# A change to a kernel

A Trainium2 kernel in Tile for eight cores. Each change is traced through the code before it is run; then its result is given, and at the end why.

## The inputs

From the reference program:

~~~python
D_MODEL = 2048
BATCH = 1
SEQ = 256
DEPTH = 2
N_MIXERS = 2
N_HGRN_LAYERS = (DEPTH + N_MIXERS - 1) // N_MIXERS
N_NSA_LAYERS = DEPTH // N_MIXERS
RMS_EPS = 1e-6
HGRN_HEAD_DIM = 128
HGRN_HEADS = D_MODEL // HGRN_HEAD_DIM
HGRN_WIDTH = HGRN_HEADS * HGRN_HEAD_DIM
HGRN_CHUNK = 64
NSA_HEAD_DIM = 128
NSA_HEADS = D_MODEL // NSA_HEAD_DIM
NSA_KV_GROUPS = 4
NSA_HPG = NSA_HEADS // NSA_KV_GROUPS
NSA_WIDTH = NSA_HEADS * NSA_HEAD_DIM
NSA_KV_WIDTH = NSA_KV_GROUPS * NSA_HEAD_DIM
N_BRANCH = 3
CMP_BLOCK = 32
CMP_STRIDE = 16
SEL_BLOCK = 64
N_SELECT = 16
WINDOW = 512
PHI_HIDDEN = 128
Q_BLOCK = 32
NSA_PROJ_SIZES = (NSA_WIDTH,) + (NSA_KV_WIDTH,) * 6 + (NSA_HEADS * N_BRANCH, NSA_WIDTH)
NSA_PROJ = sum(NSA_PROJ_SIZES)
NUM_BUCKETS = 32
MAX_DISTANCE = 128
NEG_INF = -1e30
FORCE_SCORE = 1e9
kernel_name = "hybrid_hgrn2_nsa_interleaved"
_first_inputs = setup_float32
_narrow_inputs = setup_float32
~~~

The reference program's inputs, by name, type and shape, before any split over the cores:

~~~text
x: bfloat16 [1, 256, 2048]
norm_gains: bfloat16 [2, 2048]
final_gain: bfloat16 [2048]
rel_bias: bfloat16 [32, 16]
hgrn_lb: bfloat16 [3, 2048]
hgrn_w_in: bfloat16 [1, 2048, 8192]
hgrn_head_gain: bfloat16 [1, 128]
hgrn_w_out: bfloat16 [1, 2048, 2048]
nsa_w_in: bfloat16 [1, 2048, 7216]
nsa_pe_k: bfloat16 [1, 32, 128]
nsa_pe_v: bfloat16 [1, 32, 128]
nsa_phi_k_w1: bfloat16 [1, 4096, 128]
nsa_phi_k_b1: bfloat16 [1, 128]
nsa_phi_k_w2: bfloat16 [1, 128, 128]
nsa_phi_v_w1: bfloat16 [1, 4096, 128]
nsa_phi_v_b1: bfloat16 [1, 128]
nsa_phi_v_w2: bfloat16 [1, 128, 128]
nsa_w_out: bfloat16 [1, 2048, 2048]
~~~

## The kernel

This version passes the check below. Parts that the changes do not touch are left out, as marked.

~~~python
import math
from contextlib import ExitStack
import ml_dtypes
import numpy as np
import concourse.bass as bass
from concourse import mybir
BF = mybir.dt.bfloat16
F32 = mybir.dt.float32
I32 = mybir.dt.int32
ALU = mybir.AluOpType
ACTF = mybir.ActivationFunctionType
AX = mybir.AxisListType
ET = mybir.EngineType
GROUPS = [list(range(8))]
ALL = ("core_a", "core_b", "hbm")
NEG = -1e30
def input_shard_spec():
    return {
        "hgrn_w_out": (None, None, ALL),
        "nsa_w_out": (None, None, ALL),
    }
def _bucket(d):
    d = np.maximum(d, 0)
    f = np.maximum(d, 1).astype(np.float32) / np.float32(16)
    large = 16 + (np.log(f).astype(np.float32) / np.float32(math.log(8.0)) * np.float32(16)).astype(np.int32)
    large = np.minimum(large, 31)
    return np.where(d < 16, d, large)
def _onehot():
    oh = np.zeros((33, 512), dtype=np.float32)
    d = 255 - np.arange(512)
    b = _bucket(d)
    for w in range(512):
        oh[b[w] if d[w] >= 0 else 32, w] = 1.0
    return oh.astype(ml_dtypes.bfloat16)
def _consts():
    p = np.arange(128)[:, None]
    f = np.arange(128)[None, :]
    c = np.concatenate([p == f, p <= f, p + f == 127], axis=1).astype(np.float32)
    return c.astype(ml_dtypes.bfloat16)
def kernel(tc, ins, outs):
    nc = tc.nc
    out = outs[0]
    V, S, G, T, SY = nc.vector, nc.scalar, nc.gpsimd, nc.tensor, nc.sync
    x_d = ins["x"][0]
    wi1 = ins["hgrn_w_in"][0]
    wo1 = ins["hgrn_w_out"][0]
    wi2 = ins["nsa_w_in"][0]
    wo2 = ins["nsa_w_out"][0]
    ohd = nc.inline_tensor(_onehot(), name="konehot")
    kcd = nc.inline_tensor(_consts(), name="kconst")
    skew = nc.dram_tensor("skew", [2, 512], BF)
    def sync_dep(a, b, why):
        tc.add_manual_dep(
            a.ins, b.ins.name, mybir.DependencyInfo(mybir.DependencyClass.Sync, mybir.DependencyReason.DATA), reason=why
        )
    with ExitStack() as es:
        cp = es.enter_context(tc.tile_pool(name="consts", bufs=1))
        wk = es.enter_context(tc.tile_pool(name="work", bufs=1))
        ps = es.enter_context(tc.psum_pool(name="ps", bufs=8))
        es.enter_context(tc.manual_schedule(engines={ET.PE, ET.DVE, ET.Activation, ET.SP}))
        def pt(dtype=F32):
            return ps.tile([128, 512 if dtype == F32 else 1024], dtype, tag="b", name="pb")
        def wt(shape, dtype, name, tag=None, bufs=None):
            if tag is None:
                return wk.tile(shape, dtype, name=name)
            return wk.tile(shape, dtype, tag=tag, bufs=bufs, name=name)
        def w8(name):
            return wt([128, 16, 256], BF, name, "w8", 7)
        kc = cp.tile([128, 384], BF, name="kc")
        ident = kc[:, 0:128]
# ... lines 71 to 73 left out
        rowsA = cp.tile([16, 128], BF, name="rowsA")
        rowsL = cp.tile([32, 128], BF, name="rowsL")
        V.memset(rowsL[:], 0.0)
        x3 = x_d.rearrange("(i p) c -> p i c", p=128)
        def load_x(c, eng=S):
            eng.dma_start(out=xr[:, :, c * 512 : (c + 1) * 512], in_=x3[:, :, c * 512 : (c + 1) * 512])
        SY.dma_start(out=kc[:, 0:128], in_=kcd[:, 0:128])
        load_x(0)
        pid = SY.partition_id()
        S.dma_start(out=rowsA[:], in_=ins["norm_gains"][0, :].rearrange("(a b) -> a b", b=128))
        load_x(1)
        S.preload_act_table_set("natural_log_exp_and_others")
        def kp(ap):
            return ap.rearrange("(k p) c -> p k c", p=128)
        def load_rows(t, src, c0, n, a, b):
            return SY.dma_start(out=t[:, a:b, :], in_=kp(src[a * 128 : b * 128, bass.ds(c0, n)]))
        def load_cols(t, src, c0, n, chunks):
            step = 16 // chunks
            res = []
            for kk in range(0, 16, step):
                res.append(
                    SY.dma_start(
                        out=t[:, kk : kk + step, :], in_=kp(src[kk * 128 : (kk + step) * 128, bass.ds(c0, n)])
                    )
                )
            return res
        w1 = {}
        for n, blk in (("f", 1), ("q", 0), ("z", 3), ("v", 2)):
            w1[n] = w8("w1" + n)
            if n == "f":
                for a, b in ((0, 4), (4, 8), (8, 11), (11, 14), (14, 16)):
                    load_rows(w1[n], wi1, pid * 256 + blk * 2048, 256, a, b)
                    if a == 0:
                        load_x(2, SY)
                    elif a == 4:
                        load_x(3, SY)
                        SY.dma_start(
                            out=rowsL[0:6, :],
                            in_=ins["hgrn_lb"][:, bass.ds(pid * 256, 256)].rearrange("j (a b) -> j a b", b=128),
                        )
                SY.dma_start(out=kc[:, 128:384], in_=kcd[:, 128:384])
            else:
                load_cols(w1[n], wi1, pid * 256 + blk * 2048, 256, 4)
        wo1t = w8("wo1t")
        for kk in (0, 8):
            SY.dma_start(out=wo1t[:, kk : kk + 8, :], in_=kp(wo1[kk * 128 : (kk + 8) * 128, :]))
        wkv = w8("wkv")
        load_rows(wkv, wi2, pid * 256 + 3072, 256, 0, 8)
        wq2 = w8("wq2")
        wc = wt([128, 16, 128], BF, "wc")
        load_rows(wc, wi2, pid * 128 + 2048, 128, 0, 9)
        ph2 = cp.tile([128, 2, 128], BF, name="ph2")
        zero = cp.tile([128, 512], BF, name="zero")
        V.memset(zero[:], 0.0)
        onesf = cp.tile([128, 128], F32, name="onesf")
        V.memset(onesf[:], 1.0)
        epst = cp.tile([128, 1], F32, name="epst")
        V.memset(epst[:], 1e-6)
        onesn = cp.tile([128, 128], BF, name="onesn")
        V.memset(onesn[:], 1.0 / 128.0)
        oneb = cp.tile([128, 1], BF, name="oneb")
        V.memset(oneb[:], 1.0)
        ones8 = cp.tile([8, 128], BF, name="ones8")
        V.memset(ones8[:], 1.0)
        vpid = V.partition_id()
        vpar = V.snap(vpid % 2)
        vq4 = V.snap(vpid // 4)
        vq2 = V.snap(vpid // 2)
        identf = cp.tile([128, 128], F32, name="identf")
        G.tensor_copy(identf[:], ident)
        mask_i = cp.tile([128, 384], I32, name="mask_i")
        G.memset(mask_i[:, 128:256], 1)
        for o in (0, 256):
            G.tensor_copy(mask_i[:, o : o + 128], tri)
        kk_t = cp.tile([128, 4, 640], BF, name="kkt")
        G.memset(kk_t[:], 0.0)
        sct = cp.tile([128, 2, 384], BF, name="sct")
        G.memset(sct[:], 0.0)
        def warm(n):
            pw = pt()
            for _ in range(n):
                T.matmul(pw[:], zero[:, 0:128], zero[:], start=True, stop=True)
        warm(6)
        chp = pt(BF)
        T.transpose(chp[:, 0:16], rowsA[:], ident[0:16, 0:16])
        g0 = cp.tile([128, 16], F32, name="g0")
        V.tensor_copy(g0[:], chp[:, 0:16])
        ssq8 = cp.tile([128, 2, 4], F32, name="ssq8")
        junk = wt([128, 512], BF, "junk")
        def squares(cs):
            for c in cs:
                for i in range(2):
                    S.activation(
                        junk[:], xr[:, i, c * 512 : (c + 1) * 512], ACTF.Square, accum_out=ssq8[:, i, c : c + 1]
                    )
        squares(range(4))
        xT = [wt([128, 4, 256], BF, f"xT{c}") for c in range(4)]
        def xsrc(k):
            return xT[k // 4][:, k % 4, :]
        def mmT(p, w, c0, src, ks, first, last):
            for k in ks:
                T.matmul(p[:, 0:256], w[:, k, c0 : c0 + 128], src(k), start=(k == first), stop=(k == last))
        def xtrans(kk):
            p = pt(BF)
            pv = p[:].rearrange("p (k t) -> p k t", k=4)
            for k in range(4):
                for i in range(2):
                    T.transpose(
                        pv[:, k, i * 128 : (i + 1) * 128], xr[:, i, (kk + k) * 128 : (kk + k + 1) * 128], ident
                    )
            return pv
        def xevac(kk, pv, between=(None,) * 4):
            for k in range(4):
                V.tensor_scalar(xT[kk // 4][:, k, :], pv[:, k, :], g0[:, kk + k : kk + k + 1], None, ALU.mult)
                if between[k] is not None:
                    between[k]()
        def rstd_from(ss, n, name):
            r = cp.tile([128, n], F32, name="rstd" + name)
            S.activation(r[:], ss, ACTF.Ln, scale=1.0 / 2048.0, bias=epst[:])
            S.activation(r[:], r[:], ACTF.Exp, scale=-0.5)
            return r
        pf = [pt(), pt()]
        def fproj(ks):
            for k in ks:
                for j in range(2):
                    mmT(pf[j], w1["f"], j * 128, xsrc, [k], 0, 15)
        chp2 = pt(BF)
        lraw = cp.tile([128, 3, 2], F32, name="lraw")
        lbm = cp.tile([128, 2], F32, name="lbm")
        lbe = cp.tile([128, 3, 2], F32, name="lbe")
        lbs = cp.tile([128, 2], F32, name="lbs")
        lb = cp.tile([128, 2], F32, name="lb")
        oml = cp.tile([128, 2], F32, name="oml")
        noml = cp.tile([128, 2], F32, name="noml")
        def lb_sub():
            V.tensor_tensor(lbe[:], lraw[:], lbm[:].unsqueeze(1).to_broadcast([128, 3, 2]), ALU.subtract)
            S.activation(lbe[:], lbe[:], ACTF.Exp)
        ssq = cp.tile([128, 2], F32, name="ssq")
        tv = [xtrans(0), xtrans(4)]
# ... lines 213 to 219 left out
        T.transpose(chp2[:, 0:32], rowsL[:], ident[0:32, 0:32])
        xevac(12, tv[3], (None, None, lambda: V.tensor_reduce(ssq[:], ssq8[:], AX.X, ALU.add), None))
        fproj(range(8, 16))
        rstd1 = rstd_from(ssq[:], 2, "1")
# ... lines 224 to 228 left out
        def qproj(kk):
            for j in range(2):
                mmT(pq[j], w1["q"], j * 128, xsrc, range(kk, kk + 4), 0, 15)
        V.tensor_copy(lraw[:], chp2[:, 0:6].rearrange("p (j h) -> p j h", j=3))
        V.tensor_tensor(lbm[:], lraw[:, 0, :], lraw[:, 1, :], ALU.max)
        V.tensor_tensor(lbm[:], lbm[:], lraw[:, 2, :], ALU.max)
        lb_sub()
        for i in range(2):
            V.tensor_scalar(dg[:, i, :], identf[:], rstd1[:, i : i + 1], None, ALU.mult)
            T.matmul(prb[:, i * 128 : (i + 1) * 128], onesf[:], dg[:, i, :], start=True, stop=True)
        qproj(0)
        rb1 = cp.tile([128, 256], F32, name="rb1")
        V.tensor_tensor(lbs[:], lbe[:, 0, :], lbe[:, 1, :], ALU.add)
        V.tensor_tensor(lbs[:], lbs[:], lbe[:, 2, :], ALU.add)
        V.reciprocal(lbs[:], lbs[:])
        fp = wt([128, 2, 256], F32, "fp")
# ... lines 245 to 248 left out
        for h in range(2):
            V.tensor_tensor(fp[:, h, :], fp[:, h, :], prb[:, 0:256], ALU.mult)
            V.tensor_scalar(fp[:, h, :], fp[:, h, :], -40.0, None, ALU.max)
            if h == 0:
                V.tensor_tensor(lb[:], lbe[:, 0, :], lbs[:], ALU.mult)
                V.tensor_scalar(oml[:], lb[:], -1.0, 1.0, ALU.mult, ALU.add)
                V.tensor_scalar(noml[:], lb[:], -1.0, None, ALU.add)
            S.activation(fp[:, h, :], fp[:, h, :], ACTF.Exp, scale=-1.0)
            S.activation(fb[:, h, :], fp[:, h, :], ACTF.Ln, bias=1.0)
            S.activation(fa[:, h, :], fp[:, h, :], ACTF.Ln, scale=lb[:, h : h + 1], bias=1.0)
        S.activation(rb1[:], prb[:, 0:256], ACTF.Copy)
        gpid = G.partition_id()
        rowsB = cp.tile([128, 128], BF, name="rowsB")
        G.memset(rowsB[:], 0.0)
        tab = cp.tile([64, 2], BF, name="tab")
        G.memset(tab[:], NEG)
        G.dma_start(out=rowsB[0:1, :], in_=ins["hgrn_head_gain"][0:1, :])
        G.dma_start(
# ... lines 267 to 269 left out
        onehot = cp.tile([33, 512], BF, name="onehot")
# ... lines 271 to 275 left out
        xs = cp.tile([128, 2, 256], BF, name="xs")
        G.tensor_copy(xs[:], xr[:, :, bass.ds(G.snap(gpid * 256), 256)])
        perm = cp.tile([128, 2, 2, 128], BF, name="perm")
        G.memset(perm[:], 0.0)
        for e in range(2):
            for hh in range(2):
                G.tensor_copy(perm[:, e, hh, 64 * hh : 64 * hh + 64], ident[:, e:128:2])
        kT = wt([128, 2, 256], BF, "kT")
        bb = wt([128, 2, 256], F32, "bb")
        b6 = bb[:].rearrange("p h (u i c) -> p h u i c", c=32, i=4)
        d1 = wt([128, 2, 256], F32, "d1")
        ee = cp.tile([128, 2, 48], F32, name="ee")
        eb = cp.tile([128, 2, 48], BF, name="eb")
# ... lines 289 to 294 left out
        def gate_a(h):
            V.tensor_tensor_scan(bb[:, h, :], fa[:, h, :], fb[:, h, :], 0.0, ALU.add, ALU.subtract)
            V.tensor_tensor(
                d1[:, h, :].rearrange("p (n c) -> p n c", c=32), bb[:, h, :].rearrange("p (n c) -> p n c", c=32),
                bb[:, h, 15:256:32].unsqueeze(2).to_broadcast([128, 8, 32]), ALU.subtract,
            )
            V.tensor_scalar(d1[:, h, :], d1[:, h, :], -80.0, 80.0, ALU.max, ALU.min)
            e4 = ee[:, h, 0:40].rearrange("p (u i j) -> p u i j", u=2, i=5)
            mids = b6[:, h, :, :, 15]
# ... lines 304 to 313 left out
        def gate_b(h):
            S.activation(fb[:, h, :], fb[:, h, :], ACTF.Exp, scale=-1.0)
            S.activation(xk[:, h, :], d1[:, h, :], ACTF.Exp, scale=-1.0)
            S.activation(eb[:, h, :], ee[:, h, :], ACTF.Exp)
            S.activation(xq[:, h, :], d1[:, h, :], ACTF.Exp)
            (V if h == 0 else G).tensor_scalar(kT[:, h, :], fb[:, h, :], noml[:, h : h + 1], oml[:, h : h + 1], ALU.mult, ALU.add)
            G.tensor_tensor(xqs[:, h, :], xq[:, h, :], rb1[:], ALU.mult)
        def gate_c(h):
            kv_ = kk_t[:, 2 * h : 2 * h + 2, :]
# ... lines 323 to 343 left out
        def gate_d(h):
            V.scalar_tensor_tensor(qd[:, h, :], pq[h][:, 0:256], 128.0 ** -0.5, xqs[:, h, :], ALU.mult, ALU.mult)
            V.tensor_tensor(
                qr[:, h, :].rearrange("p (i c) -> p i c", c=32), qd[:, h, 128:256].rearrange("p (i c) -> p i c", c=32),
                eb[:, h, 40:44].unsqueeze(2).to_broadcast([128, 4, 32]), ALU.mult,
            )
        gate_c(0)
        gate_d(0)
        on = wt([128, 256], F32, "on")
        og0 = wt([128, 256], BF, "og0")
        def scores(h):
            p = pt()
            for u in range(2):
                for i in range(4):
                    c0 = u * 256 + i * 32
                    T.matmul(
                        p[:, c0 : c0 + 32], kk_t[:, 2 * h + u, i * 128 : (i + 1) * 128],
                        qd[:, h, u * 128 + i * 32 : u * 128 + (i + 1) * 32], start=True, stop=True,
                    )
            T.matmul(p[:, 128:256], kk_t[:, 2 * h, 512:640], qr[:, h, :], start=True, stop=True)
            V.copy_predicated(sct[:, h, :], mask_i[:], p[:, 0:384])
        def values(h):
            po = pt()
            T.matmul(po[:, 0:256], vv[h][:, 0, :], sct[:, h, 0:256], start=True, stop=False)
            T.matmul(po[:, 128:256], vv[h][:, 1, :], sct[:, h, 256:384], start=False, stop=True)
            osq = wt([128, 256], BF, "osq", "osq", 2)
            S.activation(osq[:], po[:, 0:256], ACTF.Square)
            return po, osq
        rn = [wt([128, 256], F32, f"rn{h}") for h in range(2)]
        def hnorm_a(h, osq):
            pm = pt()
            T.matmul(pm[:, 0:256], onesn[:], osq[:], start=True, stop=True)
            return pm
        def rn_ln(h, pm):
            S.activation(rn[h][:], pm[:, 0:256], ACTF.Ln, bias=epst[:])
        def rn_exp(h):
            S.activation(rn[h][:], rn[h][:], ACTF.Exp, scale=-0.5)
        HALF = [slice(0, 128), slice(128, 256)]
        for kk in range(0, 16, 4):
            mmT(pz0, w1["z"], 0, xsrc, range(kk, kk + 4), 0, 15)
        z0 = wt([128, 256], F32, "z0")
        e0 = wt([128, 256], F32, "e0")
        S.activation(z0[:], pz0[:, 0:256], ACTF.Copy)
        G.tensor_tensor(z0[:], z0[:], rb1[:], ALU.mult)
        G.tensor_scalar(e0[:], z0[:], -40.0, None, ALU.max)
        chb = pt(BF)
        T.transpose(chb[:, 0:128], rowsB[:], ident)
        chv = cp.tile([128, 5], F32, name="chv")
        V.tensor_copy(chv[:], chb[:, 0:5])
        peb = cp.tile([128, 2, 32], BF, name="peb")
        V.tensor_copy(peb[:], chb[:, 32:96].rearrange("p (a l) -> p a l", a=2))
        g1 = chv[:, 1:3]
        vv = [wt([128, 2, 128], BF, f"vv{h}") for h in range(2)]
        pvv0 = [pt(), pt()]
        pvv1 = [pt(), pt()]
        pvv = [[p[:, 0:128] for p in pv2] for pv2 in (pvv0, pvv1)]
        def vproj(h, i, ks):
            for k in ks:
                T.matmul(pvv[h][i], xsrc(k)[:, HALF[i]], w1["v"][:, k, HALF[h]], start=(k == 0), stop=(k == 15))
        def vevac(h, i_s=(0, 1)):
            for i in i_s:
                S.activation(vv[h][:, i, :], pvv[h][i], ACTF.Copy, scale=rstd1[:, i : i + 1])
        for kk in (0, 4, 8):
            for i in range(2):
                vproj(0, i, range(kk, kk + 4))
        scores(0)
        for i in range(2):
            vproj(0, i, range(12, 16))
        vevac(0)
        pes = cp.tile([128, 32], BF, name="pes")
        V.tensor_copy(pes[:], peb[:, bass.ds(vq4, 1), :].squeeze(1))
        S.activation(e0[:], e0[:], ACTF.Exp, scale=-1.0)
        S.activation(e0[:], e0[:], ACTF.Ln, bias=1.0)
        gate_c(1)
        gate_d(1)
        vproj(1, 0, range(8))
        po0, osq0 = values(0)
        S.activation(e0[:], e0[:], ACTF.Exp, scale=-1.0)
        vproj(1, 0, range(8, 16))
        pm0 = hnorm_a(0, osq0)
        vevac(1, [0])
        rn_ln(0, pm0)
        rn_exp(0)
        vproj(1, 1, range(10))
        V.tensor_tensor(z0[:], z0[:], e0[:], ALU.mult)
        scores(1)
        vproj(1, 1, range(10, 16))
        vevac(1, [1])
        V.scalar_tensor_tensor(z0[:], po0[:, 0:256], chv[:, 0:1], z0[:], ALU.mult, ALU.mult)
        first_og = V.tensor_tensor(og0[:], z0[:], rn[0][:], ALU.mult)
        pz1 = [pt(), pt()]
        def zhalf(n, ks):
            for k in ks:
                T.matmul(pz1[n][:, 0:128], w1["z"][:, k, 128:256], xsrc(k)[:, HALF[n]], start=(k == 0), stop=(k == 15))
        zhalf(0, range(12))
        po1, osq1 = values(1)
        zhalf(0, range(12, 16))
        z1 = [wt([128, 128], F32, f"z1{n}") for n in range(2)]
        e1 = [wt([128, 128], F32, f"e1{n}") for n in range(2)]
        og1 = [wt([128, 128], BF, f"og1{n}") for n in range(2)]
        def zz1(n):
            V.tensor_tensor(z1[n][:], pz1[n][:, 0:128], rb1[:, HALF[n]], ALU.mult)
            V.tensor_scalar(e1[n][:], z1[n][:], -40.0, None, ALU.max)
        zz1(0)
        zhalf(1, range(4))
        pm1 = hnorm_a(1, osq1)
        rn_ln(1, pm1)
        S.activation(e1[0][:], e1[0][:], ACTF.Exp, scale=-1.0)
        rn_exp(1)
        S.activation(e1[0][:], e1[0][:], ACTF.Ln, bias=1.0)
        zhalf(1, range(4, 16))
        V.scalar_tensor_tensor(on[:], po1[:, 0:256], chv[:, 0:1], rn[1][:], ALU.mult, ALU.mult)
        zz1(1)
        S.activation(e1[0][:], e1[0][:], ACTF.Exp, scale=-1.0)
        S.activation(e1[1][:], e1[1][:], ACTF.Exp, scale=-1.0)
        S.activation(e1[1][:], e1[1][:], ACTF.Ln, bias=1.0)
        S.activation(e1[1][:], e1[1][:], ACTF.Exp, scale=-1.0)
        V.tensor_tensor(z1[0][:], z1[0][:], on[:, HALF[0]], ALU.mult)
        mid_og = V.tensor_tensor(og1[0][:], z1[0][:], e1[0][:], ALU.mult)
        V.tensor_tensor(z1[1][:], z1[1][:], on[:, HALF[1]], ALU.mult)
        last_og = V.tensor_tensor(og1[1][:], z1[1][:], e1[1][:], ALU.mult)
        pxs = pt(BF)
        for i in range(2):
            for j in range(2):
                T.transpose(
                    pxs[:, j * 256 + i * 128 : j * 256 + (i + 1) * 128], xs[:, i, j * 128 : (j + 1) * 128], ident
                )
        prr = pt()
        T.matmul(prr[0:2, :], tab[0:33, :], onehot[:], start=True, stop=True)
        ppe = pt()
        for e in range(2):
            for hh in range(2):
                T.matmul(
                    ppe[:, e * 16 : e * 16 + 16], perm[:, e, hh, :], pes[:, 16 * hh : 16 * hh + 16],
                    start=(hh == 0), stop=(hh == 1),
                )
        def ags(cc, moves):
            incs = [
                cc.remote_dma_broadcast_einops(d, c, remote_sem=cc.sems[n], repeat=pat)
                for n, (d, c, pat) in enumerate(moves)
            ]
            for n, (d, c, pat) in enumerate(moves):
                cc.wait_inc(cc.sems[n], incs[n], acquire=[d])
        GA = "R p f -> S p R f"
        oall = [wt([128, 8, 256], BF, "oall0"), wt([128, 8, 128], BF, "oall1"), wt([128, 8, 128], BF, "oall2")]
        with tc.collective(
            replica_groups=GROUPS, shared_outs=[o[:] for o in oall], sems=3, stream="o"
        ) as cc:
            ags(cc, [(oall[0][:], og0[:], GA)] + [(oall[1 + n][:], og1[n][:], GA) for n in range(2)])
        xsT = wt([128, 2, 256], F32, "xsT")
        V.tensor_copy(xsT[:], pxs[:, 0:512].rearrange("p (j t) -> p j t", j=2))
        xsg = wt([128, 2, 256], F32, "xsg")
        for j in range(2):
            V.tensor_scalar(xsg[:, j, :], xsT[:, j, :], g1[:, j : j + 1], None, ALU.mult)
        ld = load_rows(wkv, wi2, pid * 256 + 3072, 256, 8, 16)
        sync_dep(ld, first_og, "loads behind the gather")
        ld = load_rows(wc, wi2, pid * 128 + 2048, 128, 9, 16)
        sync_dep(ld, last_og, "loads behind the gather")
        warm(1)
        py = [[pt(), pt()], [pt(), pt()]]
        def proj1(j, n, h):
            for r in range(8):
                src = oall[0][:, r, HALF[n]] if h == 0 else oall[1 + n][:, r, :]
                T.matmul(
                    py[j][n][:, 0:128], wo1t[:, 2 * r + h, HALF[j]], src,
                    start=(h == 0 and r == 0), stop=(h == 1 and r == 7),
                )
        for n in range(2):
            for j in range(2):
                proj1(j, n, 0)
        x1T = wt([128, 2, 256], F32, "x1T")
        msg = [wt([128, 2, 128], BF, f"msg{n}") for n in range(2)]
        sqx = wt([128, 2, 256], BF, "sqx")
        pst = pt()
        x1r = wt([128, 2, 256], F32, "x1r")
        pxr = pt()
        for n in range(2):
            for j in range(2):
                proj1(j, n, 1)
            for j in range(2):
                last_msg = V.scalar_tensor_tensor(
                    msg[n][:, j, :], py[j][n][:, 0:128], g1[:, j : j + 1], xsg[:, j, HALF[n]], ALU.mult, ALU.add
                )
            for j in range(2):
                V.tensor_tensor(x1T[:, j, HALF[n]], py[j][n][:, 0:128], xsT[:, j, HALF[n]], ALU.add)
            S.activation(sqx[:, :, HALF[n]], x1T[:, :, HALF[n]], ACTF.Square)
        for n in range(2):
            for j in range(2):
                T.transpose(
                    pxr[:, n * 256 + j * 128 : n * 256 + (j + 1) * 128], x1T[:, j, HALF[n]], identf[:]
                )
            for j in range(2):
                T.matmul(pst[0:1, HALF[n]], oneb[:], sqx[:, j, HALF[n]], start=(j == 0), stop=(j == 1))
        cS = cp.tile([1, 2, 256], BF, name="cS")
        V.tensor_copy(cS[:, 0, :], pst[0:1, 0:256])
        last_c = V.tensor_tensor(cS[:, 1, :], pst[0:1, 0:256], cS[:, 0, :], ALU.subtract)
        rr = cp.tile([2, 512], BF, name="rr")
        V.tensor_copy(rr[:], prr[0:2, :])
        kx = wt([128, 2, 256], BF, "kx")
        V.tensor_copy(kx[:, :, 240:256], ppe[:, 0:32].rearrange("p (e l) -> p e l", e=2))
        cb1 = cp.tile([128, 1], F32, name="cb1")
        V.tensor_copy(cb1[:], chv[:, 3:5][:, bass.ds(vq4, 1)])
        gm = cp.tile([128, 1], F32, name="gm")
        V.tensor_scalar(gm[:], tri[:, 30:31], -1.0, 1.0, ALU.mult, ALU.add)
        xall = [wt([128, 8, 256], BF, f"xall{n}") for n in range(2)]
        cR = cp.tile([8, 2, 256], BF, name="cR")
        with tc.collective(
            replica_groups=GROUPS, shared_outs=[xall[0][:], xall[1][:], cR[:]], sems=3, stream="x"
        ) as cc:
            ags(cc, [(xall[n][:], msg[n][:].rearrange("p j t -> p (j t)"), GA) for n in range(2)]
                + [(cR[:].rearrange("p a f -> p (a f)"), cS[:].rearrange("p a f -> p (a f)"), "R p f -> S (R p) f")])
        phw = w8("phw")
        phi_k = []
        def load_phi(lh, n):
            cond = pid < 4 if n == "k" else pid >= 4
            src = ins[f"nsa_phi_{n}_w1"][0].rearrange("(lh ll dp e) h -> lh dp ll (e h)", lh=2, ll=16, e=2)
            ld = SY.dma_start(out=phw[lh * 64 : (lh + 1) * 64, :, :], in_=src[lh], cond=cond)
            if n == "k":
                phi_k.append(ld)
            else:
                tc.declare_no_dep(ld.ins, phi_k[lh].ins, reason="exactly one of the pair writes")
        ld = load_rows(wq2, wi2, pid * 256, 256, 0, 4)
        sync_dep(ld, last_msg, "loads behind the gather")
        ld = load_rows(wq2, wi2, pid * 256, 256, 4, 10)
        sync_dep(ld, last_c, "loads behind the gather")
        load_rows(wq2, wi2, pid * 256, 256, 10, 16)
        load_phi(0, "k")
        SY.dma_start(out=skew[:, :], in_=rr[:])
        load_phi(0, "v")
        biasF = cp.tile([128, 2, 384], BF, name="biasF")
        V.tensor_copy(x1r[:], pxr[:].rearrange("p (i c) -> p i c", i=2))
        def hsrc(k, n):
            return xall[n][:, k // 2, HALF[k % 2]]
        def mm2(p, w, c0, n):
            for k in range(16):
                T.matmul(p[:, HALF[n]], w[:, k, c0 : c0 + 128], hsrc(k, n), start=(k == 0), stop=(k == 15))
        pkv = [pt(), pt()]
        for n in range(2):
            for u in range(2):
                mm2(pkv[u], wkv, u * 128, n)
        stg = wt([128, 8, 256], BF, "stg")
        G.memset(stg[:], 0.0)
        rcv = wt([128, 8, 256], BF, "rcv")
        stg4 = stg[:].rearrange("p (a b) f -> p a b f", a=2)
        for u in range(2):
            last_stg = V.tensor_copy(
                stg4[:, bass.ds(vpar, 1), 2 * u : 2 * u + 2, :].squeeze(1),
                pkv[u][:, 0:256].unsqueeze(1).to_broadcast([128, 2, 256]),
            )
        with tc.collective(replica_groups=GROUPS, shared_outs=[rcv[:]], sems=1, stream="kv") as cc:
            inc = cc.remote_dma_broadcast_einops(
                rcv[:], stg[:], remote_sem=cc.sems[0], rearrange="R p S f -> S p R f"
            )
            cc.wait_inc(cc.sems[0], inc, acquire=[rcv[:]])
        load_phi(1, "k")
        sync_dep(phi_k[1], last_stg, "loads behind the exchange")
        for h in range(2):
            SY.dma_start(out=biasF[:, h, :], in_=bass.AP(skew, h * 512, [[1, 128], [1, 384]]))
        load_phi(1, "v")
        wg = wt([128, 16, 6], BF, "wg")
        SY.dma_start(out=wg[:], in_=kp(wi2[:, bass.ds(pid * 6 + 5120, 6)]))
        SY.dma_start(out=ph2[:, 0, :], in_=ins["nsa_phi_k_w2"][0])
        SY.dma_start(out=ph2[:, 1, :], in_=ins["nsa_phi_v_w2"][0])
        wz2 = w8("wz2")
        load_cols(wz2, wi2, pid * 256 + 5168, 256, 2)
        wo2t = w8("wo2t")
        gfin = cp.tile([128, 256], BF, name="gfin")
        pr2 = pt()
        for a in range(2):
            T.matmul(pr2[:, 0:256], ones8[:], cR[:, a, :], start=(a == 0), stop=(a == 1))
        for i in range(2):
            for a in range(2):
                T.matmul(
                    pr2[:, 256 + i : 257 + i], cR[:, a, i * 128 : (i + 1) * 128], ones8[:, 0:1],
                    start=(a == 0), stop=(a == 1),
                )
        rb2x = cp.tile([128, 258], F32, name="rb2x")
        S.activation(rb2x[:], pr2[:, 0:258], ACTF.Ln, scale=1.0 / 2048.0, bias=epst[:])
        S.activation(rb2x[:], rb2x[:], ACTF.Exp, scale=-0.5)
        S.preload_act_table_set("exp_and_others")
        rb2 = rb2x[:, 0:256]
        hrs = cp.tile([128, 2], F32, name="hrs")
        V.tensor_scalar(hrs[:], rb2x[:, 256:258], 0.5, None, ALU.mult)
        pcu = pt()
        mm2(pcu, wc, 0, 0)
        mm2(pcu, wc, 0, 1)
        cu = wt([128, 256], BF, "cu")
        V.tensor_tensor(cu[:], pcu[:, 0:256], rb2, ALU.mult)
        q2 = wt([128, 2, 256], BF, "q2")
        pq2 = [pt(), pt()]
        mm2(pq2[0], wq2, 0, 0)
        ppm = pt()
        for e in range(2):
            for hh in range(2):
                T.matmul(
                    ppm[:, e * 240 : (e + 1) * 240], perm[:, e, hh, :], cu[:, 16 * hh : 16 * hh + 240],
                    start=(hh == 0), stop=(hh == 1),
                )
        S.activation(kx[:, :, 0:240], ppm[:, 0:480].rearrange("p (e t) -> p e t", e=2), ACTF.Copy)
        mm2(pq2[0], wq2, 0, 1)
        kvl = wt([128, 4, 256], BF, "kvl")
        rcv4 = rcv[:].rearrange("p (n b) f -> p n b f", b=2)
# ... lines 646 to 649 left out
        V.scalar_tensor_tensor(q2[:, 0, :], pq2[0][:, 0:256], 128.0 ** -0.5, rb2, ALU.mult, ALU.mult)
        pa, pbk = [None, None], [None, None]
        nm = [cp.tile([128, 2, 2], F32, name=f"nm{h}") for h in range(2)]
        sm = [cp.tile([128, 2, 2], F32, name=f"sm{h}") for h in range(2)]
        cf = [cp.tile([128, 2, 2], F32, name=f"cf{h}") for h in range(2)]
        pr0 = [wt([128, 2, 128], BF, f"pra{h}") for h in range(2)]
        pr1 = [wt([128, 2, 256], BF, f"prb{h}") for h in range(2)]
        def logits(h):
            pa[h] = pt()
            pbk[h] = pt()
            for b in range(2):
                o = pbk[h][:, b * 128 : (b + 1) * 128]
                T.matmul(o, q2[:, h, 0:128], kvl[:, 2 * b, 0:128], start=True, stop=False)
                T.matmul(o, flip, biasF[:, h, 128:256], start=False, stop=True)
            for b in range(2):
                o = pa[h][:, b * 256 : (b + 1) * 256]
                T.matmul(o, q2[:, h, 128:256], kvl[:, 2 * b, :], start=True, stop=False)
                T.matmul(o, flip, biasF[:, h, 0:256], start=False, stop=True)
        def lsrc(h, i):
            return (pbk[h][:, 0:256] if i == 0 else pa[h][:]).rearrange("p (b s) -> p b s", b=2)
        def pdst(h, i):
            return pr0[h] if i == 0 else pr1[h]
        def smax_r(h, i):
            V.tensor_reduce(nm[h][:, i, :], lsrc(h, i), AX.X, ALU.max, negate=True)
        def smax_e(h, i, bs=(0, 1)):
            for b in bs:
                S.activation(
                    pdst(h, i)[:, b, :], lsrc(h, i)[:, b, :], ACTF.Exp, bias=nm[h][:, i, b : b + 1],
                    accum_out=sm[h][:, i, b : b + 1],
                )
        def norm_a(h, i_s):
            V.scalar_tensor_tensor(
                cf[h][:, i_s, :], gt[:, i_s, 3 * h + 1 : 3 * h + 3], 1.0, sm[h][:, i_s, :], ALU.add, ALU.mult
            )
        def norm_b(h, i):
            for b in range(2):
                if (h, i) == (1, 1):
                    S.activation(pdst(h, i)[:, b, :], pdst(h, i)[:, b, :], ACTF.Copy, scale=cf[h][:, i, b : b + 1])
                else:
                    (G if (h, i) == (0, 1) else V).tensor_scalar(
                        pdst(h, i)[:, b, :], pdst(h, i)[:, b, :], cf[h][:, i, b : b + 1], None, ALU.mult
                    )
        prT0 = wt([128, 4, 128], BF, "prT0")
        prT1 = wt([128, 8, 128], BF, "prT1")
        mm2(pq2[1], wq2, 128, 0)
        pvt = pt(BF)
        for b in range(2):
# ... lines 697 to 704 left out
        for ll in range(16):
            for e in range(2):
# ... lines 707 to 710 left out
                if ll == 0 and e == 0:
                    for ld in phi_k:
                        sync_dep(mm, ld, "first half of the pair")
        ph2s = cp.tile([128, 128], BF, name="ph2s")
        u = cp.tile([128, 15], F32, name="u")
        u2 = cp.tile([128, 15], F32, name="u2")
        gu = cp.tile([128, 15], BF, name="gu")
        smax_r(0, 0)
        smax_e(0, 0)
        smax_r(0, 1)
        V.tensor_tensor(cb1[:], cb1[:], pcm[:, 15:16], ALU.add)
        smax_e(0, 1, [0])
        V.tensor_scalar(ph2s[:], ph2[:, bass.ds(vq4, 1), :].squeeze(1), 0.5, None, ALU.mult)
        V.tensor_scalar(u[:], pcm[:, 0:15], cb1[:], None, ALU.add)
        S.activation(u2[:], pcm[:, 0:15], ACTF.Square, bias=cb1[:])
        V.scalar_tensor_tensor(u2[:], u2[:], 1.0 / 0.044715, u[:], ALU.add, ALU.mult)
# ... lines 727 to 730 left out
        gt = cp.tile([128, 2, 6], F32, name="gt")
        pg = pt()
        pw2 = pt()
        def gates(i):
            for k in range(16):
                T.matmul(
                    pg[:, i * 8 : i * 8 + 6], hsrc(k, i), wg[:, k, :], start=(k == 0), stop=(k == 15)
                )
# ... lines 739 to 745 left out
        cms = cp.tile([128, 16], BF, name="cms")
# ... lines 747 to 755 left out
        cma = cp.tile([128, 8, 16], BF, name="cma")
        cma4 = cma[:].rearrange("p (n g) j -> p n g j", n=2)
        cmv = cp.tile([128, 4, 32], BF, name="cmv")
        G.memset(cmv[:], 0.0)
        vcm = cp.tile([128, 4, 128], BF, name="vcm")
        G.memset(vcm[:], 0.0)
        with tc.collective(replica_groups=GROUPS, shared_outs=[cma[:]], sems=1, stream="c") as cc:
# ... lines 763 to 767 left out
        cmk = cp.tile([128, 16], BF, name="cmk")
# ... lines 769 to 773 left out
        gc = cp.tile([128, 2, 2], F32, name="gc")
# ... lines 775 to 781 left out
        zt = [wt([128, 2, 128], F32, f"zt{i}") for i in range(2)]
        def zmm(i, h, ks):
            for k in ks:
                T.matmul(
                    pz2[i][h][:, h * 128 : (h + 1) * 128], wz2[:, k, h * 128 : (h + 1) * 128], hsrc(k, i),
                    start=(k == 0), stop=(k == 15),
                )
        def zgate(i, hs):
            n = hs.stop - hs.start
            V.tensor_tensor(
                zg[i][:, hs, :], pz2[i][hs.start][:, hs.start * 128 : hs.stop * 128].rearrange("p (h t) -> p h t", h=n),
                rb2x[:, HALF[i]].unsqueeze(1).to_broadcast([128, n, 128]), ALU.mult,
            )
        def zgate2(i, hs):
            S.activation(zt[i][:, hs, :], zg[i][:, hs, :], ACTF.Tanh, scale=0.5)
        def zgate3(i, hs):
            V.scalar_tensor_tensor(zg[i][:, hs, :], zt[i][:, hs, :], 1.0, zg[i][:, hs, :], ALU.add, ALU.mult)
# ... lines 799 to 813 left out
        cmx = cp.tile([128, 4], F32, name="cmx")
        cl = cp.tile([128, 4, 15], F32, name="cl")
        csm = cp.tile([128, 2, 2], F32, name="csm")
        ccf = cp.tile([128, 2, 2], F32, name="ccf")
        pcr = cp.tile([128, 4, 32], BF, name="pcr")
# ... lines 819 to 842 left out
        pcT = cp.tile([128, 128], BF, name="pcT")
# ... lines 844 to 866 left out
        def att(i, hs):
            V.scalar_tensor_tensor(
                at[i][:, hs.start * 128 : hs.stop * 128], po[i][hs.start][:, hs.start * 128 : hs.stop * 128], 0.25,
                zg[i][:, hs, :].rearrange("p h t -> p (h t)"), ALU.mult, ALU.mult,
            )
# ... lines 872 to 896 left out
        with tc.collective(replica_groups=GROUPS, shared_outs=[a[:] for a in alls], sems=4, stream="a") as cc:
            ags(cc, [(aall[i][h][:], at[i][:, HALF[h]], GA) for i in range(2) for h in range(2)])
        PIECES = [(0, 0, 128), (0, 128, 128), (1, 0, 128), (1, 128, 64), (1, 192, 64)]
        py3 = [pt() for _ in PIECES]
        def proj2(n, h):
            i, c, w = PIECES[n]
            for r in range(8):
                T.matmul(
                    py3[n][:, 0:w], aall[i][h][:, r, :], wo2t[:, 2 * r + h, c : c + w],
                    start=(r == 0 and h == 0), stop=(r == 7 and h == 1),
                )
# ... lines 908 to 921 left out
        with tc.collective(replica_groups=GROUPS, shared_outs=falls, sems=5, stream="f") as cc:
            ags(cc, [(falls[n], msgf[n][:], GA) for n in range(5)])
        fin = wt([128, 2, 8, 256], BF, "fin", "xx", 1)
        ss3 = cp.tile([128, 3], F32, name="ss3")
        eps3 = cp.tile([128, 1], F32, name="eps3")
# ... lines 927 to 929 left out
        def store(i, r, n):
            SY.dma_start(
                out=out[0, i * 128 : (i + 1) * 128, r * 256 : (r + n) * 256],
                in_=fin[:, i, r : r + n].rearrange("p r c -> p (r c)"),
            )
        fb04 = fb0.rearrange("p (a r) f -> p r a f", a=2)
        def scale0(r, n, act=False):
            o = fin[:, 0, r : r + n].rearrange("p r (a c) -> p r a c", a=2)
            src = fb04[:, r : r + n, :, 0:128]
            if act:
                S.activation(o, src, ACTF.Copy, scale=r30[:])
            else:
                V.tensor_scalar(o, src, r30[:], None, ALU.mult)
# ... lines 943 to 952 left out
        r31 = cp.tile([128, 1], F32, name="rstdf1")
# ... lines 954 to 957 left out
        def fin1(r, n, a, act=False):
            if a == 0:
                o, src = fin[:, 1, r : r + n, 0:128], fb1[:, r : r + n, 0:128]
            else:
                o = fin[:, 1, r : r + n, 128:256].rearrange("p r (a c) -> p r a c", a=2)
                src = fb2[:, r : r + n, :, 0:64]
            if act:
                S.activation(o, src, ACTF.Copy, scale=r31[:])
            else:
                V.tensor_scalar(o, src, r31[:], None, ALU.mult)
# ... lines 968 to 977 left out
~~~

## The check

Each version is built for the chip and then run in the instruction-level simulator with its race detector on. The run must end, and the outputs must be finite and agree with the reference within bounds. A version can fail by a data race, a semaphore race, a deadlock, NaN or inf, wrong values, a read of memory that it has not written, or a refusal by the build. The simulator fills memory that was never written with NaN and refuses most reads of bytes that still belong to an earlier tile. Tile gives a tile its slot at its first write; tiles of one tag take their slots in the order in which the code first writes them, while other ready work may be reordered; a deadlock over slots is found when the kernel is built.

## Change 1, to the kernel above

~~~diff
--- before.py
+++ after.py
@@ -121,7 +121,7 @@
         load_rows(wkv, wi2, pid * 256 + 3072, 256, 0, 8)
         wq2 = w8("wq2")
         wc = wt([128, 16, 128], BF, "wc")
-        load_rows(wc, wi2, pid * 128 + 2048, 128, 0, 9)
+        load_rows(wc, wi2, pid * 128 + 2048, 128, 0, 4)
         ph2 = cp.tile([128, 2, 128], BF, name="ph2")
         zero = cp.tile([128, 512], BF, name="zero")
         V.memset(zero[:], 0.0)
@@ -421,62 +421,59 @@
         S.activation(e0[:], e0[:], ACTF.Exp, scale=-1.0)
         vproj(1, 0, range(8, 16))
         pm0 = hnorm_a(0, osq0)
+        pxs = pt(BF)
+        for i in range(2):
+            for j in range(2):
+                T.transpose(
+                    pxs[:, j * 256 + i * 128 : j * 256 + (i + 1) * 128], xs[:, i, j * 128 : (j + 1) * 128], ident
+                )
         vevac(1, [0])
         rn_ln(0, pm0)
         rn_exp(0)
         vproj(1, 1, range(10))
         V.tensor_tensor(z0[:], z0[:], e0[:], ALU.mult)
+        V.scalar_tensor_tensor(z0[:], po0[:, 0:256], chv[:, 0:1], z0[:], ALU.mult, ALU.mult)
+        first_og = V.tensor_tensor(og0[:], z0[:], rn[0][:], ALU.mult)
         scores(1)
         vproj(1, 1, range(10, 16))
         vevac(1, [1])
-        V.scalar_tensor_tensor(z0[:], po0[:, 0:256], chv[:, 0:1], z0[:], ALU.mult, ALU.mult)
-        first_og = V.tensor_tensor(og0[:], z0[:], rn[0][:], ALU.mult)
+        xsT = wt([128, 2, 256], F32, "xsT")
+        V.tensor_copy(xsT[:], pxs[:, 0:512].rearrange("p (j t) -> p j t", j=2))
         pz1 = [pt(), pt()]
         def zhalf(n, ks):
             for k in ks:
                 T.matmul(pz1[n][:, 0:128], w1["z"][:, k, 128:256], xsrc(k)[:, HALF[n]], start=(k == 0), stop=(k == 15))
-        zhalf(0, range(12))
+        zhalf(0, range(14))
         po1, osq1 = values(1)
-        zhalf(0, range(12, 16))
+        zhalf(0, range(14, 16))
         z1 = [wt([128, 128], F32, f"z1{n}") for n in range(2)]
         e1 = [wt([128, 128], F32, f"e1{n}") for n in range(2)]
+        t1 = [wt([128, 128], F32, f"t1{n}") for n in range(2)]
         og1 = [wt([128, 128], BF, f"og1{n}") for n in range(2)]
         def zz1(n):
             V.tensor_tensor(z1[n][:], pz1[n][:, 0:128], rb1[:, HALF[n]], ALU.mult)
             V.tensor_scalar(e1[n][:], z1[n][:], -40.0, None, ALU.max)
+            V.scalar_tensor_tensor(t1[n][:], po1[:, HALF[n]], chv[:, 0:1], z1[n][:], ALU.mult, ALU.mult)
         zz1(0)
-        zhalf(1, range(4))
+        xsg = wt([128, 2, 256], F32, "xsg")
+        for j in range(2):
+            V.tensor_scalar(xsg[:, j, :], xsT[:, j, :], g1[:, j : j + 1], None, ALU.mult)
+        zhalf(1, range(6))
         pm1 = hnorm_a(1, osq1)
         rn_ln(1, pm1)
         S.activation(e1[0][:], e1[0][:], ACTF.Exp, scale=-1.0)
         rn_exp(1)
         S.activation(e1[0][:], e1[0][:], ACTF.Ln, bias=1.0)
-        zhalf(1, range(4, 16))
-        V.scalar_tensor_tensor(on[:], po1[:, 0:256], chv[:, 0:1], rn[1][:], ALU.mult, ALU.mult)
+        zhalf(1, range(6, 16))
         zz1(1)
+        S.activation(e1[1][:], e1[1][:], ACTF.Exp, scale=-1.0)
         S.activation(e1[0][:], e1[0][:], ACTF.Exp, scale=-1.0)
-        S.activation(e1[1][:], e1[1][:], ACTF.Exp, scale=-1.0)
         S.activation(e1[1][:], e1[1][:], ACTF.Ln, bias=1.0)
         S.activation(e1[1][:], e1[1][:], ACTF.Exp, scale=-1.0)
-        V.tensor_tensor(z1[0][:], z1[0][:], on[:, HALF[0]], ALU.mult)
-        mid_og = V.tensor_tensor(og1[0][:], z1[0][:], e1[0][:], ALU.mult)
-        V.tensor_tensor(z1[1][:], z1[1][:], on[:, HALF[1]], ALU.mult)
-        last_og = V.tensor_tensor(og1[1][:], z1[1][:], e1[1][:], ALU.mult)
-        pxs = pt(BF)
-        for i in range(2):
-            for j in range(2):
-                T.transpose(
-                    pxs[:, j * 256 + i * 128 : j * 256 + (i + 1) * 128], xs[:, i, j * 128 : (j + 1) * 128], ident
-                )
-        prr = pt()
-        T.matmul(prr[0:2, :], tab[0:33, :], onehot[:], start=True, stop=True)
-        ppe = pt()
-        for e in range(2):
-            for hh in range(2):
-                T.matmul(
-                    ppe[:, e * 16 : e * 16 + 16], perm[:, e, hh, :], pes[:, 16 * hh : 16 * hh + 16],
-                    start=(hh == 0), stop=(hh == 1),
-                )
+        for n in range(2):
+            V.tensor_tensor(t1[n][:], t1[n][:], rn[1][:, HALF[n]], ALU.mult)
+        mid_og = V.tensor_tensor(og1[0][:], t1[0][:], e1[0][:], ALU.mult)
+        last_og = V.tensor_tensor(og1[1][:], t1[1][:], e1[1][:], ALU.mult)
         def ags(cc, moves):
             incs = [
                 cc.remote_dma_broadcast_einops(d, c, remote_sem=cc.sems[n], repeat=pat)
@@ -490,17 +487,13 @@
             replica_groups=GROUPS, shared_outs=[o[:] for o in oall], sems=3, stream="o"
         ) as cc:
             ags(cc, [(oall[0][:], og0[:], GA)] + [(oall[1 + n][:], og1[n][:], GA) for n in range(2)])
-        xsT = wt([128, 2, 256], F32, "xsT")
-        V.tensor_copy(xsT[:], pxs[:, 0:512].rearrange("p (j t) -> p j t", j=2))
-        xsg = wt([128, 2, 256], F32, "xsg")
-        for j in range(2):
-            V.tensor_scalar(xsg[:, j, :], xsT[:, j, :], g1[:, j : j + 1], None, ALU.mult)
         ld = load_rows(wkv, wi2, pid * 256 + 3072, 256, 8, 16)
         sync_dep(ld, first_og, "loads behind the gather")
-        ld = load_rows(wc, wi2, pid * 128 + 2048, 128, 9, 16)
+        load_rows(wc, wi2, pid * 128 + 2048, 128, 4, 6)
+        ld = load_rows(wc, wi2, pid * 128 + 2048, 128, 6, 12)
         sync_dep(ld, last_og, "loads behind the gather")
-        warm(1)
-        py = [[pt(), pt()], [pt(), pt()]]
+        py = [[pt() for _ in range(2)] for _ in range(2)]
+        py = [[py[n][j] for n in range(2)] for j in range(2)]
         def proj1(j, n, h):
             for r in range(8):
                 src = oall[0][:, r, HALF[n]] if h == 0 else oall[1 + n][:, r, :]
@@ -511,8 +504,17 @@
         for n in range(2):
             for j in range(2):
                 proj1(j, n, 0)
+        prr = pt()
+        T.matmul(prr[0:2, :], tab[0:33, :], onehot[:], start=True, stop=True)
+        ppe = pt()
+        for e in range(2):
+            for hh in range(2):
+                T.matmul(
+                    ppe[:, e * 16 : e * 16 + 16], perm[:, e, hh, :], pes[:, 16 * hh : 16 * hh + 16],
+                    start=(hh == 0), stop=(hh == 1),
+                )
         x1T = wt([128, 2, 256], F32, "x1T")
-        msg = [wt([128, 2, 128], BF, f"msg{n}") for n in range(2)]
+        msg = [[wt([128, 128], BF, f"msg{n}{j}") for j in range(2)] for n in range(2)]
         sqx = wt([128, 2, 256], BF, "sqx")
         pst = pt()
         x1r = wt([128, 2, 256], F32, "x1r")
@@ -522,18 +524,36 @@
                 proj1(j, n, 1)
             for j in range(2):
                 last_msg = V.scalar_tensor_tensor(
-                    msg[n][:, j, :], py[j][n][:, 0:128], g1[:, j : j + 1], xsg[:, j, HALF[n]], ALU.mult, ALU.add
+                    msg[n][j][:], py[j][n][:, 0:128], g1[:, j : j + 1], xsg[:, j, HALF[n]], ALU.mult, ALU.add
                 )
             for j in range(2):
                 V.tensor_tensor(x1T[:, j, HALF[n]], py[j][n][:, 0:128], xsT[:, j, HALF[n]], ALU.add)
             S.activation(sqx[:, :, HALF[n]], x1T[:, :, HALF[n]], ACTF.Square)
-        for n in range(2):
+        def x1stat(n):
             for j in range(2):
                 T.transpose(
                     pxr[:, n * 256 + j * 128 : n * 256 + (j + 1) * 128], x1T[:, j, HALF[n]], identf[:]
                 )
             for j in range(2):
                 T.matmul(pst[0:1, HALF[n]], oneb[:], sqx[:, j, HALF[n]], start=(j == 0), stop=(j == 1))
+        xall = [[wt([128, 8, 128], BF, f"xall{n}{j}") for j in range(2)] for n in range(2)]
+        with tc.collective(
+            replica_groups=GROUPS, shared_outs=[a[:] for b in xall for a in b], sems=4, stream="x"
+        ) as cc:
+            ags(cc, [(xall[n][j][:], msg[n][j][:], GA) for n in range(2) for j in range(2)])
+        def hsrc(k, n):
+            return xall[n][k % 2][:, k // 2, :]
+        pkv = [pt(), pt()]
+        def kvproj(n, j):
+            for u in range(2):
+                for k in range(j, 16, 2):
+                    T.matmul(
+                        pkv[u][:, HALF[n]], wkv[:, k, u * 128 : (u + 1) * 128], hsrc(k, n),
+                        start=(k == 0), stop=(k == 15),
+                    )
+        x1stat(0)
+        kvproj(0, 0)
+        x1stat(1)
         cS = cp.tile([1, 2, 256], BF, name="cS")
         V.tensor_copy(cS[:, 0, :], pst[0:1, 0:256])
         last_c = V.tensor_tensor(cS[:, 1, :], pst[0:1, 0:256], cS[:, 0, :], ALU.subtract)
@@ -545,13 +565,9 @@
         V.tensor_copy(cb1[:], chv[:, 3:5][:, bass.ds(vq4, 1)])
         gm = cp.tile([128, 1], F32, name="gm")
         V.tensor_scalar(gm[:], tri[:, 30:31], -1.0, 1.0, ALU.mult, ALU.add)
-        xall = [wt([128, 8, 256], BF, f"xall{n}") for n in range(2)]
         cR = cp.tile([8, 2, 256], BF, name="cR")
-        with tc.collective(
-            replica_groups=GROUPS, shared_outs=[xall[0][:], xall[1][:], cR[:]], sems=3, stream="x"
-        ) as cc:
-            ags(cc, [(xall[n][:], msg[n][:].rearrange("p j t -> p (j t)"), GA) for n in range(2)]
-                + [(cR[:].rearrange("p a f -> p (a f)"), cS[:].rearrange("p a f -> p (a f)"), "R p f -> S (R p) f")])
+        with tc.collective(replica_groups=GROUPS, shared_outs=[cR[:]], sems=1, stream="c") as cc:
+            ags(cc, [(cR[:].rearrange("p a f -> p (a f)"), cS[:].rearrange("p a f -> p (a f)"), "R p f -> S (R p) f")])
         phw = w8("phw")
         phi_k = []
         def load_phi(lh, n):
@@ -562,8 +578,9 @@
                 phi_k.append(ld)
             else:
                 tc.declare_no_dep(ld.ins, phi_k[lh].ins, reason="exactly one of the pair writes")
-        ld = load_rows(wq2, wi2, pid * 256, 256, 0, 4)
+        ld = load_rows(wc, wi2, pid * 128 + 2048, 128, 12, 16)
         sync_dep(ld, last_msg, "loads behind the gather")
+        load_rows(wq2, wi2, pid * 256, 256, 0, 4)
         ld = load_rows(wq2, wi2, pid * 256, 256, 4, 10)
         sync_dep(ld, last_c, "loads behind the gather")
         load_rows(wq2, wi2, pid * 256, 256, 10, 16)
@@ -572,15 +589,12 @@
         load_phi(0, "v")
         biasF = cp.tile([128, 2, 384], BF, name="biasF")
         V.tensor_copy(x1r[:], pxr[:].rearrange("p (i c) -> p i c", i=2))
-        def hsrc(k, n):
-            return xall[n][:, k // 2, HALF[k % 2]]
         def mm2(p, w, c0, n):
             for k in range(16):
                 T.matmul(p[:, HALF[n]], w[:, k, c0 : c0 + 128], hsrc(k, n), start=(k == 0), stop=(k == 15))
-        pkv = [pt(), pt()]
-        for n in range(2):
-            for u in range(2):
-                mm2(pkv[u], wkv, u * 128, n)
+        kvproj(0, 1)
+        kvproj(1, 0)
+        kvproj(1, 1)
         stg = wt([128, 8, 256], BF, "stg")
         G.memset(stg[:], 0.0)
         rcv = wt([128, 8, 256], BF, "rcv")
~~~

### Trace

1. The hunks in order.
   - `wc` first load shrinks from rows 0..9 to 0..4.
   - `pxs` (tag "b", 8 banks) and its four transposes move up behind `hnorm_a(0, osq0)`. `first_og` moves ahead of `scores(1)`. `xsT` moves up.
   - The `zhalf` splits change from 12/4 to 14/2 and from 4/12 to 6/10. New `t1[n]` replaces `on`; `xsg` moves up. Two ScalarE exponentials swap.
   - The old `pxs`, `prr` and `ppe` blocks go; `prr` and `ppe` reappear after `proj1(j, n, 0)`.
   - `wc` loads become 4..6, 6..12 and, later, 12..16. `warm(1)` goes, and `py` is built in two steps.
   - `msg` becomes four [128,128] tiles and `xall` four [128,8,128]. Collective "x" gets 4 semaphores and moves ahead of the statistics. `cR` gets its own collective, `sems=1, stream="c"`.
   - `x1stat` and `kvproj` are new functions; `hsrc` is redefined, and `pkv` accumulates in four calls.

2. Weight coverage. `wc` rows are 0..4, 4..6, 6..12 and 12..16, which is all 16 with no overlap. `wq2` remains 0..4, 4..10, 10..16, and `wkv` 0..8, 8..16. In tag "w8" the first writes stay f, q, z, v, wo1t, wkv, wq2, phw, wz2, wo2t. `wc` is outside that tag, so slot order there is unchanged.

3. Could SP block itself? Its order is wkv 8..16 behind `first_og`, wc 4..6, wc 6..12 behind `last_og`, wc 12..16 behind `last_msg`, wq2 0..4, then wq2 4..10 behind `last_c`. `last_c` now needs `x1stat(1)`, which follows `kvproj(0, 0)` on PE. That call reads all even rows of `wkv`, issued first, and `xall[0][0]`, whose send needs only `msg`. It needs neither `wc` nor `wq2`, so no cycle exists.

4. PSUM slots around the early `pxs`. Possible live tiles at its first write are `pvv1[0]`, `po0`, `pm0`, and `pq[1]` until `gate_d(1)`: five with `pxs`. Then `pvv1[1]` and the `scores(1)` tile make seven at most. On DVE the `po0` reader precedes the `scores(1)` copy, and `xsT` follows it. `po0` is freed by work needing `pm0` and the e0 chain, all earlier on PE. `pz1[0]`, `po1`, `pz1[1]` and `pm1` follow, while `vevac(1, ...)`, `first_og` and `rn_ln(0, pm0)` have freed their banks. No freeing instruction needs a later PE instruction.

5. Slots in the second stretch. First writes run four `py`, `prr`, `ppe`, `pxr`, `pst`: exactly eight. `prr` and `ppe` are held until `V.tensor_copy(rr[:], prr[0:2, :])` and the `kx` copy, which sit on DVE behind `last_c`, hence behind `kvproj(0, 0)`. That call wants two more banks for `pkv`. Can they come free without `last_c`? `py` is read by the `msg` and `x1T` lines, needing only `proj1(j, n, 1)`, already passed on PE. Four banks come back and two are wanted, so this suspicion of deadlock ends there.

6. Values on the gated path. Old: `on = po1*gain*rn`, then z1*on*e1. New: `t1 = po1*gain*z1`, then times `rn[1][:, HALF[n]]`, then times e1. The product is the same, in fp32. `zz1(0)` is called after `po1, osq1 = values(1)`, so the name exists and the bank is written. Each `scalar_tensor_tensor` has one PSUM tensor, an SBUF pointer scalar and an SBUF tensor, within the PSUM page's limit in the Trainium skill of one PSUM tensor input for VectorE.

7. Does `po1` get a bank conflict, now that DVE reads it near ScalarE's `S.activation(osq[:], po[:, 0:256], ACTF.Square)`? The PSUM page counts ScalarE read against VectorE read as a collision. Tile serialises two engines on one bank within a tensor, and both reads are of tile `po1`. They are ordered.

8. The swapped exponentials: `e1[1]` gets Exp, Ln, Exp and `e1[0]` its last Exp, each tile in its own order. `e1[1]` needs `zz1(1)`, which follows and depends on `zhalf(1, range(6, 16))`. Nothing there waits on the swapped line.

9. `xsT` and `xsg` now come early. `xs` is written by `G.tensor_copy(xs[:], ...)` from `xr`, long before in the code. `g1 = chv[:, 1:3]` is set above, and `chv` is copied from `chb` earlier on DVE. `xsg` is complete before `last_msg` reads it.

10. `py` indexing. The first list is [n][j]; the second gives `py[j][n]`, matching `py[j][n][:, 0:128]`. Four distinct tiles remain.

11. Index check of `hsrc`. Old: `xall[n][:, k // 2, HALF[k % 2]]` with the message laid out (j t). New: `xall[n][k % 2][:, k // 2, :]`. For k=0: tile j=0, rank 0. For k=7: j=1, rank 3. For k=15: j=1, rank 7. Equal data, [128,128] each.

12. Accumulation in `pkv`. `kvproj(0, 0)` runs k=0,2,..,14 with start at 0, for u=0 then u=1 in separate banks. `x1stat(1)` writes other banks. `kvproj(0, 1)` runs k=1,..,15 with stop at 15. Only then does `kvproj(1, 0)` set start at k=0 in HALF[1]; that clears the whole bank's bits, as the PSUM page says, but HALF[0] is finished and its data survives. All 16 k per half are summed once. `pst` likewise finishes HALF[0] before starting HALF[1].

13. Gather "x": four moves, `sems=4`, one semaphore each, and `wait_inc` acquires each `d`. Sends on every core need only `msg`, so no core's "x" depends on another's `cR`. `cR` needs `last_c`, which needs "x" arrived: one direction only. `cR` is read by `pr2` after its acquire.

14. `stream="c"` is also the name used by the later `cma` collective, with `sems=1` too. Could a `cma` increment meet the `cR` wait? Each collective takes its own `cc.sems` in its own `with`, but what equal stream names share is not printed, and the body of the `cma` collective is left out. The Trainium skill does not say. This remains open and is not a finding.

15. Space: `t1` adds 2×512 bytes per partition and `on` (1024 bytes) is never written now. The `msg` and `xall` totals are unchanged, so growth is at most 1024 bytes.

16. Weighing. No printed line yields a fault. The riskiest new access is `kvproj(0, 0)` taking two banks while `prr` and `ppe` are held; the `x1T` reads of `py`, which need only earlier PE work, close it. The shared stream name is the residual risk, and would most likely show as a semaphore race. The forecast is that the version passes.

Verdict before the run: it passes the check (chance of passing: 76 in 100).

### Result

The version passed the check.

## Why change 1 passed

A near version read memory that it had not written, or went out of bounds:

~~~text
concourse.bass_interp.WorkerFailure: Worker process crashed during simulation: 1 (exit code 1), 2 (exit code 1), 3 (exit code 1), 4 (exit code 1), 5 (exit code 1), 7 (exit code 1), 8 (exit code 1)
Worker 1 raised RuntimeError: Attempt to read data for sbuf tensor xall00_775 (id: 97) accessed memory that's uninitialized
(The other workers' errors are in this exception's `raised`, and on stderr.)
~~~

From that version to this one:

~~~diff
--- before.py
+++ after.py
@@ -538,4 +538,8 @@
                 T.matmul(pst[0:1, HALF[n]], oneb[:], sqx[:, j, HALF[n]], start=(j == 0), stop=(j == 1))
         xall = [[wt([128, 8, 128], BF, f"xall{n}{j}") for j in range(2)] for n in range(2)]
+        with tc.collective(
+            replica_groups=GROUPS, shared_outs=[a[:] for b in xall for a in b], sems=4, stream="x"
+        ) as cc:
+            ags(cc, [(xall[n][j][:], msg[n][j][:], GA) for n in range(2) for j in range(2)])
         def hsrc(k, n):
             return xall[n][k % 2][:, k // 2, :]
@@ -563,9 +567,6 @@
         V.tensor_scalar(gm[:], tri[:, 30:31], -1.0, 1.0, ALU.mult, ALU.add)
         cR = cp.tile([8, 2, 256], BF, name="cR")
-        with tc.collective(
-            replica_groups=GROUPS, shared_outs=[a[:] for b in xall for a in b] + [cR[:]], sems=5, stream="x"
-        ) as cc:
-            ags(cc, [(xall[n][j][:], msg[n][j][:], GA) for n in range(2) for j in range(2)]
-                + [(cR[:].rearrange("p a f -> p (a f)"), cS[:].rearrange("p a f -> p (a f)"), "R p f -> S (R p) f")])
+        with tc.collective(replica_groups=GROUPS, shared_outs=[cR[:]], sems=1, stream="c") as cc:
+            ags(cc, [(cR[:].rearrange("p a f -> p (a f)"), cS[:].rearrange("p a f -> p (a f)"), "R p f -> S (R p) f")])
         phw = w8("phw")
         phi_k = []
~~~

The most breakable place is `kvproj(0, 0)`, which now reads `xall[0][0]` ahead of the statistics `cS` and the `cR` gather. Those tiles are filled only by the pushes of the gather, so the reads must come after a declaration that orders them. The printed order is right: the "x" collective, with `ags(cc, [(xall[n][j][:], msg[n][j][:], GA) ...])`, stands before `kvproj(0, 0)`. Inside `ags`, `cc.wait_inc(cc.sems[n], incs[n], acquire=[d])` executes nothing itself; it makes this core's later reads of `d` wait for the count. A read traced before it gets no wait.

The near version shows that. There the collective holding all four `xall` moves stood after `cR`, with `sems=5`, behind `kvproj(0, 0)` in program order. The matmul therefore read `xall[0][0]` with no wait for the gather, and the message names it: "xall00_775 ... accessed memory that's uninitialized". Moving the four moves up, and leaving `cR` alone with `sems=1`, is the difference. The rule comes from the settled meaning of `wait_inc`; the tile comes from the message.

The sends need only `msg`, so no cycle forms through `last_c`. In `pkv`, `HALF[0]` ends at k=15 before the start of `HALF[1]` at k=0 clears the bank's bits.

On a chip. No chip run of this version is shown, and a pass in the simulator leaves that open.

The trace in hindsight. The forecast was right. Step 13 comes near the deciding order (`cR` is read "after its acquire"; four moves, one semaphore each, for `xall`), but it never says outright that `kvproj(0, 0)` comes after the acquire of `xall[0][0]`. Step 16 ranked the PSUM banks as riskiest, while the near version failed on the gather's position.

Step 4 is false where it counts `first_og` among the instructions that free a bank, and where it says that `po0` is freed by work needing `pm0`. The last reader of `po0` is `V.scalar_tensor_tensor(z0[:], po0[:, 0:256], ...)`, just before `first_og`; it needs the e0 chain but not `rn[0]`, so not `pm0`, and `first_og` itself reads no PSUM. The count of seven is not shown to be wrong, though `pq[1]` rests partly on left-out lines. Step 15 holds: `t1` adds 2×512 = 1024 bytes, and `on` is still declared but never written.

Step 14's doubt about `stream="c"` is settled for this check by the pass.

To carry over. When a consumer of a gathered buffer is moved earlier, check that the `wait_inc` with that buffer in `acquire=` is traced before the first read, and that the gather's sources do not depend on that read.
